# A change to a kernel

A Trainium2 kernel in raw Bass. Each change is traced through the code before it is run; then its result is given, and at the end why.

## The inputs

From the reference program:

~~~python
D_MODEL = 1024
BATCH = 1
SEQ = 1024
DEPTH = 2
N_MIXERS = 2
EPS = 1e-6
A_EXPAND = 2
A_WIDTH = A_EXPAND * D_MODEL
A_CHUNK = 128
A_HEADS = 16
A_HEAD_DIM = A_WIDTH // A_HEADS
B_GROUPS = ((128, 1), (512, 4), (2048, 16))
B_N_GROUPS = len(B_GROUPS)
B_HEADS = 16
B_HEAD_DIM = 64
B_WIDTH = B_HEADS * B_HEAD_DIM
B_QKV = B_N_GROUPS * 3 * B_WIDTH
B_TOTAL_HEADS = B_N_GROUPS * B_HEADS
REL_BUCKETS = 32
REL_EXACT = 8
REL_MAX_DISTANCE = 1024
N_A_LAYERS = (DEPTH + 1) // 2
N_B_LAYERS = DEPTH // 2
NEG_INF = -1e30
DEPTH_2 = 1
N_META = 16
CHUNK = 128
PAD = CHUNK - N_META
HEAD_DIM = 64
SB_HEADS = 4
SB_W = SB_HEADS * HEAD_DIM
SSD_HEADS = 8
SSD_W = SSD_HEADS * HEAD_DIM
SSD_GROUPS = 2
SSD_STATE = 128
SSD_CONV = 4
SSD_CONV_DIM = SSD_W + 2 * SSD_GROUPS * SSD_STATE
HG_HEADS = 4
HG_DK = 64
HG_DV = 64
HG_W = HG_HEADS * HG_DV
D_MIX = SB_W + SSD_W + HG_W
D_FF = 4 * D_MODEL
TINY = 1e-30
_first_inputs = second_inputs
_narrow_inputs = second_inputs
def setup_inputs(seed=0):
    out = dict(first_inputs(seed))
    for name, value in second_inputs(seed + 1).items():
        if name != "x":
            out[name + "_2"] = value
    return out
def setup_inputs(seed=0):
    import zlib
    import numpy as np
    out = dict(_drawn_inputs(seed))
    spreads = {}
    factors = {'ssd_D_2': 29.437}
    for name, (base, spread) in spreads.items():
        noise = np.random.default_rng([zlib.crc32(name.encode()), seed]).standard_normal(out[name].shape)
        drawn = base * np.exp(spread * noise) if base else spread * noise
        out[name] = jnp.asarray(drawn.astype(out[name].dtype))
    for name, factor in factors.items():
        out[name] = (out[name] * factor).astype(out[name].dtype)
    return out
~~~

## The kernel

This version passes the check below. Parts that the changes do not touch are left out, as marked.

~~~python
from contextlib import ExitStack
import numpy as np
import concourse.bass as bass
import concourse.mybir as mybir
F32 = mybir.dt.float32
F32R = mybir.dt.float32r
ACT = mybir.ActivationFunctionType
ALU = mybir.AluOpType
AX = mybir.AxisListType
P = 128
T = 1024
D = 1024
KT = D // P
EPS = 1e-6
HALF = 512
# ... lines 16 to 28 left out
    def ps(self, name, shape):
        return self.stack.enter_context(self.nc.psum_tensor(f"{self.name}_{name}", shape, F32))
    def sem(self, name):
        self.used.append(self.nc.alloc_semaphore(f"{self.name}_{name}"))
        return self.used[-1]
# ... lines 34 to 50 left out
        self.eng, self.sem, self.base, self.n = eng, sem, 0, 0
# ... lines 52 to 61 left out
        self.nc, self.raw, self.hi, self.lo, self.uses, self.ran = st.nc, [], [], [], [], []
# ... lines 63 to 95 left out
    def split(self, pe, b, n):
        pe.wait_ge(self.lo_done[b], self.uses[b] + n + 1)
    def upper(self, pe, b, n):
        pe.wait_ge(self.hi_done[b], self.uses[b] + n + 1)
    def products(self, out, b, act_hi, act_lo, cols, ks=range(KT)):
        for k in ks:
            w = slice(k * P, k * P + P)
            for m, (wp, ap) in enumerate(((self.hi, act_hi), (self.lo, act_hi), (self.hi, act_lo))):
                last = self.nc.tensor.matmul(out, wp[b][:, w], ap[:, k, cols],
                                             start=(k == 0 and m == 0), stop=(k == KT - 1 and m == 2))
        return last
META = 16
U_SQ, U_SK = 8, 10
A_HEADS = 16
GROUPS = ((1, 1024), (4, 256), (16, 64))
WINDOW = 64
B_HEADS = 16
B_PAIRS = B_HEADS // 2
VEC = 384
BV = 3 * VEC
FAR = 1e30
REL_BUCKETS = 32
# ... lines 118 to 124 left out
        return {n: tuple(st.sb(f"{n}_{part}", [P, KT // 2, HALF], F32R) for part in ("hi", "lo")) for n in names}
def half_tiles(nc, name):
    with Stage(nc, name) as st:
        return tuple(st.sb(part, [P, KT, HALF], F32R) for part in ("hi", "lo"))
# ... lines 129 to 131 left out
        first = st.sb("first", [P, KT * P])
# ... lines 133 to 138 left out
class Pairs:
# ... lines 140 to 143 left out
        self.hi = [st.sb(f"p_hi{i}", [P, HALF], F32R) for i in range(slots)]
        self.lo = [st.sb(f"p_lo{i}", [P, HALF], F32R) for i in range(slots)]
# ... lines 146 to 148 left out
        first, second = self.raws[j % 2]
# ... lines 150 to 158 left out
        first, second = self.raws[j % 2]
# ... lines 160 to 162 left out
        first, second = self.raws[j % 2]
# ... lines 164 to 166 left out
        first, second = self.raws[j % 2]
# ... lines 168 to 170 left out
        first, second = self.raws[j % 2]
# ... lines 172 to 188 left out
    def products(self, out, n, block, start, ks=range(KT // 2)):
        b = n % self.slots
        for k in ks:
            cols = slice(k * P, k * P + P)
            for m, (wp, ap) in enumerate(((self.hi, block[0]), (self.lo, block[0]), (self.hi, block[1]))):
# ... lines 194 to 200 stand in the diff
    halves = (first_half, second_half)
    with Stage(nc, "ag") as st:
# ... lines 203 to 205 left out
        blocks = dict(blocks)
        for name in ("b11", "t2"):
            blocks[name] = tuple(st.sb(f"{name}_{part}", [P, KT // 2, HALF], F32R) for part in ("hi", "lo"))
# ... lines 209 to 214 left out
            y_next = tuple(outs.sb(f"y_{part}", [P, KT, HALF], F32R) for part in ("hi", "lo"))
        vst = st.sb("vst", [P, 2, 4, KT, P])
        first, second, spare, v = over_w
# ... lines 218 to 222 left out
        gain = st.sb("gain", [P, KT])
# ... lines 224 to 228 left out
        inv_col = st.sb("inv_col", [P, KT])
# ... lines 230 to 236 stand in the diff
        s_norms = st.sem("norms_in")
        s_gain, s_eps, s_cst, s_lnp, s_hi, s_lo, s_sq, s_acc, s_tot, s_rms, s_icol, s_irow = (
            st.sem(n) for n in ("gain_in", "eps_s", "cst_in", "lnp_in", "hi_s", "lo_s", "sq_s", "acc_s", "tot_s", "rms_s", "icol_s", "irow_s"))
        s_bin_v, s_bmm, s_bv, s_bout, s_ev, s_ysq, s_yacc, s_ytot, s_yln, s_inv = (
# ... lines 241 to 245 left out
        s_xin = st.sems("x_again", 3)
# ... lines 247 to 252 stand in the diff
        passes = [(0, (0, 1, 2, 3)), (0, (7, 4, 5, 6))] + [(f, tuple(range(KT))) for f in range(1, 4)]
        v_units = [(f, ms, kp, pi) for pi, (f, ms) in enumerate(passes) for kp in range(4)]
        NV = len(v_units)
        v_pairs = NV // 2
        order, count = {}, 0
# ... lines 258 to 262 left out
        NO = len(outs)
        n_all = v_pairs + NO
# ... lines 265 to 287 left out
        hot, far, table = scr[0:REL_BUCKETS, 0:BV], scr[0:B_HEADS, BV:2 * BV], scr[0:REL_BUCKETS, 2 * BV:2 * BV + 3 * B_HEADS]
# ... lines 289 to 575 left out
        def _(pe):
# ... lines 577 to 668 left out
            def sums(h):
                pe.wait_ge(s_yacc, (KT - 2) * (h + 1))
                nc.tensor.matmul(total[:, :], ones, inv[:, halves[h]], start=True, stop=False)
                pe.wait_ge(s_ysq, KT * (h + 1))
                nc.tensor.matmul(total[:, :], ones, sq[1][:, :], start=False, stop=True).then_inc(s_ytot, 1)
            lower, upper = tuple(range(KT)), tuple(range(KT, H))
            for n in range(NO):
# ... lines 676 to 692 left out
                if n == KT:
                    sums(0)
# ... lines 695 to 701 stand in the diff
            dve.wait_ge(s_gain, 16)
# ... lines 703 to 908 left out
                nc.vector.scalar_tensor_tensor(x[:, k, first_half], nm[k % 2], norms["post0"][:, k:k + 1], x_kept[:, k, first_half],
                                               ALU.mult, ALU.add).then_inc(s_nx, 1)
# ... lines 911 to 920 left out
                nc.vector.scalar_tensor_tensor(x[:, k, first_half], x[:, k, first_half], norms["pre1"][:, k:k + 1], inv[:, first_half],
                                               ALU.mult, ALU.mult).then_inc(s_nxh, 1)
# ... lines 923 to 928 left out
            for n, (h, c) in enumerate(outs):
# ... lines 930 to 945 left out
                if 0 < c < KT - 1:
                    dve.wait_ge(s_ysq, KT * h + c + 1)
                    if c == 1:
                        nc.vector.tensor_tensor(inv[:, halves[h]], sq[0][:, :], sq[1][:, :], ALU.add).then_inc(s_yacc, 1)
                    else:
                        dve.wait_ge(s_yacc, (KT - 2) * h + c - 1)
                        nc.vector.tensor_tensor(inv[:, halves[h]], inv[:, halves[h]], sq[c % 2][:, :], ALU.add).then_inc(s_yacc, 1)
# ... lines 953 to 957 left out
                if n >= KT + 6:
# ... lines 959 to 964 stand in the diff
            pool.dma_start(hot, a["hot"]).then_inc(s_bin_v, 16)
            pool.dma_start(far, a["far"]).then_inc(s_bin_v, 16)
            pool.dma_start(table, a["rel_bias"]).then_inc(s_bin_v, 16)
            pool.wait_ge(s_bv, 3)
            for gr in range(3):
                pool.dma_start(vecs[gr * B_HEADS:(gr + 1) * B_HEADS, :], far[:, gr * VEC:(gr + 1) * VEC]).then_inc(s_bout, 16)
            pool.wait_ge(s_bout, 48)
            for gr in range(3):
                for h in range(0, B_HEADS, 4):
                    pool.dma_start(tiles[gr * B_HEADS + h:gr * B_HEADS + h + 4, :, :],
                                   bass.AP(vecs.tensor, (gr * B_HEADS + h) * VEC + P - 1, [[VEC, 4], [-1, P], [1, 2 * P]])).then_inc(s_bout, 16)
# ... lines 976 to 981 left out
        first, second = raws
# ... lines 983 to 985 left out
        self.hi, self.lo = [r[0] for r in ring], [r[1] for r in ring]
# ... lines 987 to 989 left out
        before = self.N * (j - 1)
# ... lines 991 to 1042 left out
    def products(self, out, n, block, start, ks):
        b = n % self.slots
        for k in ks:
            cols = slice(k * P, k * P + P)
            for m, (wp, ap) in enumerate(((self.hi, block[0]), (self.lo, block[0]), (self.hi, block[1]))):
                last = self.nc.tensor.matmul(out, wp[b][:, cols], ap[:, k, :], start=start and k == 0 and m == 0,
                                             stop=k == KT // 2 - 1 and m == 2, skip_group_check=True)
        return last
BIAS_TILES = (3, 2, 1)
def attention_tiles(nc):
    with Stage(nc, "at") as st:
# ... lines 1054 to 1057 left out
        last = [[st.sb(f"bias2{h}", [P, P])] for h in range(2)]
        logit = [st.sb(f"logit{b}", [P, 2, 256]) for b in range(2)]
# ... lines 1060 to 1067 stand in the diff
    width = (256, 256, 128)
    with Stage(nc, "da") as st:
        q_odd, k_odd, v, bias, logit, p, pt = over_yo
# ... lines 1071 to 1073 left out
        x_again = over_same_bytes(nc, "da_y", [P, KT, T])
        blocks = dict(blocks)
        for name in ("t2", "t3", "b22"):
            blocks[name] = tuple(st.sb(f"{name}_{part}", [P, KT // 2, HALF], F32R) for part in ("hi", "lo"))
        k_even = st.sb("k_even", [P, T + 2 * WINDOW])
        o = st.sb("o", [P, tiles, P])
        before = st.sb("before", [P, tiles, P])
# ... lines 1081 to 1089 left out
        top = st.sb("top", [P, tiles, 2])
# ... lines 1091 to 1095 left out
        gain = st.sb("gain", [P, KT])
# ... lines 1097 to 1100 left out
        halves = [slice(h * HALF, h * HALF + HALF) for h in range(2)]
# ... lines 1102 to 1106 left out
        ysq = [v_new[0][:, hs] for hs in halves]
# ... lines 1108 to 1114 stand in the diff
        out_bank, tr_bank, turned = (bx, by, bz, bv), (tr, pv, qk[0]), ((tr, pv), qk)
        v_w = [[lo[:, :, 256 * u + P * i:256 * u + P * i + P] for i in range(2)] for u in range(2)]
        b12 = [lo[:, 4 * i:4 * i + 4, second_half] for i in range(2)]
        (s_vt, s_vts, s_v8, s_v9, s_qk, s_max, s_exp, s_t, s_pt, s_pv, s_rden, s_o, s_keep, s_bias, s_odma, s_pads, s_zero, s_l, s_ldma, s_dln) = (
            st.sem(x) for x in ("vt", "vts", "v8", "v9", "qk_s", "max", "exp", "t", "pt_s", "pv_s", "rden_s", "o_s", "keep", "bias_s", "odma", "pads", "zero", "l", "ldma", "den_ln"))
        s_ident, s_eps, s_m, s_xp, s_sq, s_acc, s_tot, s_ln, s_inv, s_kept, s_xh, s_hi, s_lo, s_std, s_out = (
            st.sem(x) for x in ("ident_in", "eps_s", "m_s", "xp", "sq_s", "acc_s", "tot_s", "ln_s", "inv_s", "kept", "xh", "hi_s", "lo_s", "std_mm", "std_out"))
        s_sums, s_bhi, s_blo, s_xc, s_zc, s_n2, s_n3, s_c11, s_c12, s_c21, s_c22 = (
            st.sem(x) for x in ("sums", "block_hi", "block_lo", "x_copy", "z_copy", "n2_s", "n3_s", "c11_s", "c12_s", "c21_s", "c22_s"))
        s_lnd, s_share, s_lns, s_merge, s_before, s_stored, s_yt = (
# ... lines 1125 to 1130 stand in the diff
        pairs = []
# ... lines 1132 to 1166 left out
        use = lambda j: (j % 2, 2 + (j - 8) // 2)
# ... lines 1168 to 1336 left out
        def _(act):
# ... lines 1338 to 1412 left out
            def sums(b):
                act.wait_ge(s_merge, MERGE * b + 5)
                nc.scalar.activation(lns[:, :, :], wsum[:, :, :], ACT.Ln).then_inc(s_lns, 1)
# ... lines 1416 to 1482 left out
            def rms(out, total, sem, n, done_sem=None):
                nc.scalar.activation(out, total, ACT.Ln, bias=eps[:, :], scale=1.0 / D).then_inc(sem, 1)
                act.wait_ge(sem, n)
                last = nc.scalar.activation(out, out, ACT.Exp, scale=-0.5)
                if done_sem is not None:
                    last.then_inc(done_sem, 1)
            def split(j):
                b, n = use(j)
                w.split_hi(act, b, n, free=(seven.multiplied, NB - 2 + 2 * (j == 8)) if j < 10 else (w.multiplied[b], w.ran[b] + (j - 8) // 2))
# ... lines 1492 to 1518 left out
            for j in range(8, 24):
# ... lines 1520 to 1523 left out
                if j == 17:
                    act.wait_ge(s_ytot, 1)
# ... lines 1526 to 1531 left out
                nc.scalar.activation(yo[:, c, halves[h]], out_bank[j % 4][:, :], ACT.Copy).then_inc(s_ev, 1)
                if c >= 2:
                    act.wait_ge(s_yacc, 6 * h + max(1, c - 2))
# ... lines 1535 to 1547 stand in the diff
                b = u % 2
                for k in ks:
                    ws = slice(k * P, k * P + P)
                    wp = (w.hi[b][:, ws], w.lo[b][:, ws]) if u < 2 else (v_w[b][0][:, k, :], v_w[b][1][:, k, :])
                    ap = blocks["b11" if k < 4 else "b21"] if h == 0 else b12 if k < 4 else blocks["b22"]
                    for m, (x, y) in enumerate(((0, 0), (1, 0), (0, 1))):
                        last = nc.tensor.matmul((early_bank, late_bank)[h][u][:, :], wp[x], ap[y][:, k % 4, :], start=k == 0 and m == 0,
                                                stop=k == KT - 1 and m == 2, skip_group_check=True)
                    if k == KT - 1:
# ... lines 1557 to 1563 stand in the diff
                    first_products(u, 0, range(4, KT))
# ... lines 1565 to 1665 left out
            def sums(h):
                pe.wait_ge(s_yacc, 6 * h + 6)
                nc.tensor.matmul(tr_bank[h][:, :], ones, yacc[:, halves[h]], start=True, stop=False)
                pe.wait_ge(s_ysq, KT * h + KT)
                nc.tensor.matmul(tr_bank[h][:, :], ones, ysq[1], start=False, stop=True).then_inc(s_ytot, 1)
# ... lines 1671 to 1693 left out
            for j in range(10, 24):
# ... lines 1695 to 1699 left out
                wait(pe, s_ysq, j - 11)
                h = out_of(j)[0]
                b_out(j, h, order, j == 16).then_inc(w.multiplied[j % 2], 1)
# ... lines 1703 to 1712 stand in the diff
            def old_x(k):
                wait(dve, s_xp, k - 1)
                nc.vector.tensor_tensor(m_x[k % 2], yo[:, k, second_half], inv[:, second_half], ALU.mult).then_inc(s_m, 1)
# ... lines 1716 to 1718 left out
            def total(k):
# ... lines 1720 to 1967 left out
            def next_lower(k):
# ... lines 1969 to 1975 stand in the diff
                    nc.vector.tensor_tensor(xacc[:, :], xsq[0], xsq[1], ALU.add).then_inc(s_xacc, 1)
                elif k > 1:
                    dve.wait_ge(s_xacc, k - 1)
                    nc.vector.tensor_tensor(xacc[:, :], xacc[:, :], xsq[k % 2], ALU.add).then_inc(s_xacc, 1)
            for j in range(8, 24):
# ... lines 1981 to 1991 left out
                if 0 < c < KT - 1:
                    dve.wait_ge(s_ysq, KT * h + c + 1)
                    if c == 1:
                        nc.vector.tensor_tensor(yacc[:, halves[h]], ysq[0], ysq[1], ALU.add).then_inc(s_yacc, 1)
                    else:
# ... lines 1997 to 2002 stand in the diff
META = 16
LM = T + META
PIECES = ((0, 352), (352, 696), (696, LM))
U_Z, U_HQ, U_HG, U_SQ, U_SK, U_SV, U_X, U_DT, U_HF, U_HI = 0, 4, 6, 8, 10, 12, 14, 22, 23, 25
N_UNITS = 27
SB_HEADS, HD = 4, 64
SSD_HEADS, GH = 8, 4
NCH = L2 // P
FIRST = 5
# ... lines 2012 to 2017 left out
        self.nc, self.proj, self.conv, self.o_cat, self.first, self.count = st.nc, proj, conv, o_cat, first, count
        self.k, self.t, self.cst = keep, tile, cst
        self.lead = 1 if first == 0 else 0
        self.phases = [(i, ph) for i in range(count) for ph in (self.LEAD_PHASES if i < self.lead else range(self.PHASES))]
        self.pX, self.pB, self.pA, self.pO = bank
# ... lines 2023 to 2035 left out
        first = i < self.lead
# ... lines 2037 to 2053 left out
        nc, t, ident, upto = self.nc, self.t, self.cst["ident"], self.cst["upto"]
# ... lines 2055 to 2129 left out
        heads = lambda bank: bank[:, :].rearrange("p (h d) -> p h d", h=SSD_HEADS)
# ... lines 2131 to 2181 left out
            link(nc.vector.tensor_tensor(by_group, by_group, self.spread(t["rms"], GH * HD), ALU.mult))
            nc.vector.tensor_tensor(by_group, by_group, self.k["gn"].rearrange("p (g w) -> p g w", g=2), ALU.mult).then_inc(self.s_out, 1)
def stick_steps():
    steps = []
    for qb in range(2):
        t0 = 1 + 4 * qb
        for kt in range(t0 + 3, -1, -1):
            first = max(kt, t0)
# ... lines 2190 to 2202 left out
def stick_tiles(nc):
# ... lines 2204 to 2210 stand in the diff
    DT, apart = 6, 20
# ... lines 2212 to 2229 left out
    neg_tri, neg_ones, neg, blocks = (cst[n] for n in ("neg_suffix", "neg_ones", "not_before", "block64"))
    with Stage(nc, "pr") as st:
        heads, (acc_lo, tri_r, ones_r) = heads
# ... lines 2233 to 2245 left out
        late, late_in = slice(META + HALF, LM), slice(HALF, T)
# ... lines 2247 to 2249 left out
        total = st.sb("total", [P, LM])
# ... lines 2251 to 2256 left out
        post = st.sb("post", [P, KT])
        pre = st.sb("pre", [P, KT])
# ... lines 2259 to 2266 stand in the diff
        by_unit = lambda t: t[:, :].rearrange("p (u t) -> p u t", t=P)
        head = lambda t: t[:, :].rearrange("p (h d) -> p h d", d=HD)
        small = sd_tile["small"]
        sd_tile = dict(sd_tile, seg=[by_unit(e[0]), by_unit(e[1])], x=head(sp_[0]), xdt=head(sp_[1]), xw=head(wt[0]), y=head(wt[1]), yd=head(acc),
                       xbc0=total[:, 0:8 * P].rearrange("p (u t) -> p u t", t=P), ss=small[:, 0:2], lnm=small[:, 2:4], rms=small[:, 4:6])
# ... lines 2272 to 2278 stand in the diff
            st.sem(n) for n in ("mm", "ev_s", "psq", "blk", "pb_s", "r_s", "nrm_s", "vt_s", "cm", "ce_exp", "ce_ln", "ce_s", "out_s", "chain_c"))
# ... lines 2280 to 2394 left out
        def _(act):
# ... lines 2396 to 2510 left out
            def phase(k):
# ... lines 2512 to 2517 left out
                if k == hg_from + 3:
                    act.wait_ge(h_dist, 1)
                    nc.scalar.activation(hg["dist"][:, :, :, :], hg["dist"][:, :, :, :], ACT.Exp).then_inc(h_ed, 1)
# ... lines 2521 to 2524 left out
# ... lines 2525 to 2533 stand in the diff
                    for j in (1, 2):
                        c0, c1 = PIECES[j]
# ... lines 2536 to 2539 left out
            nc.tensor.matmul(pb[:, :], ones, total[:, late], start=True, stop=True).then_inc(s_tot, 1)
            pe.wait_ge(s_table, 16)
            def piece(p, ks=range(KT)):
                u, j = p // 3, p % 3
                c0, c1 = PIECES[j]
# ... lines 2545 to 2551 stand in the diff
# ... lines 2552 to 2638 left out
        def _(dve):
# ... lines 2640 to 2822 left out
            def sums(c):
                f, soft, key, logf, cum = hg["raw"][1][:, 4:6, :] if c else hg["f0"][:, :, :], hg["soft"][:, :, :], hg["key"][c][:, :, :], hg["logf"], hg["cum"]
                n, links = 2 - c, 0 if c else 2
                dve.wait_ge(h_soft, n)
                wait(dve, h_end, n - 1)
                wait(dve, h_cum, n - 1)
                wait(dve, h_dist, n - 1)
                nc.vector.scalar_tensor_tensor(key, f, 0.0, soft, ALU.max, ALU.add).then_inc(h_lk, 1)
                nc.vector.scalar_tensor_tensor(logf[:, :, :], f, 0.0, soft, ALU.min, ALU.subtract).then_inc(h_c, 1)
                dve.wait_ge(h_c, links + 1)
                nc.vector.tensor_scalar(logf[:, :, :], logf[:, :, :], LN_TINY, None, ALU.max).then_inc(h_c, 1)
                dve.wait_ge(h_c, links + 2)
                if c == 0:
                    nc.vector.memset(logf[:, :, 0:P - META], 0.0).then_inc(h_c, 1)
                    dve.wait_ge(h_c, 5)
                for hp in range(2):
                    last = nc.vector.tensor_tensor_scan(cum[:, hp, :], ones, logf[:, hp, :], 0.0, ALU.mult, ALU.add)
                last.then_inc(h_cum, 1)
            def distances():
                dve.wait_ge(h_cum, 1)
                flat = hg["cum"][:, :, :].rearrange("p h t -> p (h t)")
                for l in range(LEVELS):
                    B = 2 << l
# ... lines 2846 to 2859 left out
            def phase(k):
# ... lines 2861 to 2878 left out
                if k == hg_from + 7:
                    key = hg["key"][0]
                    dve.wait_ge(h_key, 2)
                    nc.vector.memset(key[:, :, 0:P - META], 0.0).then_inc(h_kz, 1)
                    dve.wait_ge(h_kz, 1)
                    dve.wait_ge(h_end, 2)
                    nc.vector.tensor_tensor(hg["kend"][0][:, :, :], hg["kend"][0][:, :, :], key[:, :, :], ALU.mult).then_inc(h_done, 1)
                    dve.wait_ge(h_done, 1)
            drive(dve, piece, slot, phase)
# ... lines 2888 to 2894 stand in the diff
        mag, soft, logf, cum = (hg[name] for name in ("mag", "soft", "logf", "cum"))
        qe = [st.sb("qe0", [P, 2, P]), hg["qe"]]
# ... lines 2897 to 2914 left out
        ss = st.sb("ss", [P, 4])
# ... lines 2916 to 2925 stand in the diff
        s_gate, s_gg, s_ftr, s_fhi, s_flo, s_dhi = (st.sem(v) for v in ("gate_s", "gate_gain", "rows_tr", "rows_hi", "rows_lo", "rows_hi_dve"))
# ... lines 2927 to 3118 left out
        def _(dve):
            chain, chain_o = Chain(dve, s_c), Chain(dve, s_co)
            nc.vector.memset(state[:, :, :], 0.0).then_inc(s_state, 1)
            def sums(n, b):
                chain.start(n - 2, 2)
                dve.wait_ge(s_soft, n - 1)
                wait(dve, s_sc, 2 * (n - 2))
                wait(dve, s_end, n - 2)
                nc.vector.scalar_tensor_tensor(key[b][:, :, :], raw[b][:, 4:6, :], 0.0, soft[:, :, :], ALU.max, ALU.add).then_inc(s_lk, 1)
                chain.link(nc.vector.scalar_tensor_tensor(logf[:, :, :], raw[b][:, 4:6, :], 0.0, soft[:, :, :], ALU.min, ALU.subtract))
                chain.link(nc.vector.tensor_scalar(logf[:, :, :], logf[:, :, :], LN_TINY, None, ALU.max))
                for hp in range(2):
                    last = nc.vector.tensor_tensor_scan(cum[:, hp, :], one, logf[:, hp, :], 0.0, ALU.mult, ALU.add)
                last.then_inc(s_cum, 1)
            def distances(n):
# ... lines 3134 to 3136 left out
                for l in range(LEVELS):
                    B = 2 << l
# ... lines 3139 to 3209 left out
class Hgrn:
    PHASES = 8
    def __init__(self, st, proj, o_cat, keep, tile, bank, cst, first, count):
        self.nc, self.proj, self.o_cat, self.first, self.count = st.nc, proj, o_cat, first, count
        self.k, self.t, self.cst = keep, tile, cst
        self.sc, self.pT, self.pO, self.pS, self.pG = bank
# ... lines 3216 to 3236 left out
        nc, t, ident = self.nc, self.t, self.cst["ident"]
# ... lines 3238 to 3326 left out
    def dve(self, dve, i, ph):
# ... lines 3328 to 3344 left out
        if ph == 1:
            dve.wait_ge(self.s_cum, i + 1)
            wait(dve, self.s_dqk, i)
            for l in range(LEVELS):
                B = 2 << l
# ... lines 3350 to 3387 left out
        if ph == 7:
            dve.wait_ge(self.s_op, i + 1)
            wait(dve, self.s_left, 16 * i)
            nc.vector.tensor_copy(t["o"], self.pO[:, 0:2 * P].rearrange("p (h d) -> p h d", d=HD)).then_inc(self.s_o, 1)
            dve.wait_ge(self.s_o, i + 1)
            link(nc.vector.tensor_tensor(t["osq"], t["o"], t["o"], ALU.mult))
# ... lines 3394 to 3400 stand in the diff
    mlp = [[(kind, h, qr, i) for qr in range(quarters) for kind in ("up", "down") for i in range(KT)] for h in range(2)]
# ... lines 3402 to 3407 left out
    count = NCH - first
# ... lines 3409 to 3411 left out
    with Stage(nc, "om") as st:
# ... lines 3413 to 3418 left out
        gain = st.sb("gain", [P, KT])
# ... lines 3420 to 3430 left out
        hg_tile = dict(raw=room("raw", 8, P), masked=room("masked", LEVELS + 1, P), one=room("one", P), prob=[room(f"prob{x}", P) for x in range(4)],
                       qe=sd_tile["bt"], add=sd_tile["cbm"], dist=level(hi_f, 0), dq=level(hi_f, 2 * P), dk=level(lo_f, 0), tm=tok(free[0][7]),
                       o=head(free[1][7][:, 0:2 * P]), osq=head(free[1][7][:, 2 * P:]), ss=small[:, 6:10], ln=small[:, 10:14], rr=small[:, 14:18])
# ... lines 3434 to 3440 stand in the diff
        s_o = st.sems("o_in", tiles // 2)
        (s_gain, s_eps, s_tr, s_hi, s_lo, s_ev, s_sq, s_acc, s_tot, s_ln, s_inv, s_hi2, s_lo2, s_hh, s_hl, s_done) = (
# ... lines 3443 to 3446 left out
        tr_bank = lambda g: bank[g % 6]
# ... lines 3448 to 3483 left out
            def split(n):
                if n < NU:
                    w.split_hi(act, n % 2, n // 2)
# ... lines 3487 to 3574 left out
            def split(n):
                if n < NU:
                    w.split_lo(dve, n % 2, n // 2)
# ... lines 3578 to 3651 left out
def build(nc, a, out):
    vhat = nc.dram_tensor("vhat", [A_HEADS, P, KT, P], F32).ap()
    vecs = nc.dram_tensor("vecs", [len(GROUPS) * B_HEADS, VEC], F32).ap()
    tiles = nc.dram_tensor("bias_tiles", [len(GROUPS) * B_HEADS, P, 2 * P], F32).ap()
    o_dram = nc.dram_tensor("o_groups", [len(GROUPS), T, D], F32).ap()
    lse_dram = nc.dram_tensor("lse_groups", [len(GROUPS), T, B_HEADS], F32).ap()
    proj = nc.dram_tensor("proj", [N_UNITS, P, L2], F32).ap()
    conv = nc.dram_tensor("conv", [8, P, L2], F32).ap()
    o_cat = nc.dram_tensor("o_cat", [T, D], F32).ap()
    x_dram = nc.dram_tensor("x_again", [P, KT, T], F32).ap()
    y_dram = nc.dram_tensor("y_rows", [A_HEADS, P, HALF], F32).ap()
    where = constants()[1]
    late = where["neg_suffix"][0]
    total = sum(n for _, n in where.values())
    with Stage(nc, "all") as top:
        ident = top.sb("ident", [P, P])[:, :]
# ... lines 3668 to 3673 stand in the diff
        next_blocks = block_tiles(nc, "na", ("b11", "b21"))
        hi = top.sb("hi", [P, KT, LM], F32R)
        x_kept = over_same_bytes(nc, "x_kept", [P, KT, LM])[:, :, META:]
# ... lines 3677 to 3679 left out
        lo = top.sb("lo", [P, KT, LM], F32R)
        hi_t, lo_t, inv_t = hi[:, :, META:], lo[:, :, META:], inv[:, 0:T]
        lead = [t[:, :, 0:META] for t in (hi, lo)]
        over_w = pair_tiles(nc)
        w = Stream(top, 2)
        y_of["raw"] = over_same_bytes(nc, "y_raw", [P, A_HEADS, HALF])
        over_yo = attention_tiles(nc)
# ... lines 3687 to 3701 stand in the diff
            keep = {name: st.sb(name, shape).ap() for name, shape in shapes.items()}
            with Stage(nc, "hp") as hp:
                heads = stick_tiles(nc)
                hg = dict(raw=[hp.sb(f"raw{b}", [P, 8, P]) for b in range(2)])
# ... lines 3706 to 3715 stand in the diff
def by_feature(x):
# ... lines 3717 to 3733 left out
    q, k, vv, z, xs, bm, cm, dt, hq, hf_, hi_, hg = np.split(w2, cut, axis=1)
# ... lines 3735 to 3740 left out
    lead = np.concatenate([np.zeros((P - 16, D), np.float32), v["meta_tokens_2"]], 0)
# ... lines 3742 to 3771 left out
~~~

## The check

Each version is built for the chip and then run in the instruction-level simulator with its race detector on. The run must end, and the outputs must be finite and agree with the reference within bounds. A version can fail by a data race, a semaphore race, a deadlock, NaN or inf, wrong values, a read of memory that it has not written, or a refusal by the build. The simulator fills memory that was never written with NaN and refuses most reads of bytes that still belong to an earlier tile.

## Change 1, to the kernel above

~~~diff
--- before.py
+++ after.py
@@ -194,7 +194,7 @@
                 last = self.nc.tensor.matmul(out, wp[b][:, cols], ap[:, k, :], start=start and k == 0 and m == 0,
                                              stop=k == KT // 2 - 1 and m == 2, skip_group_check=True)
         return last
-def gmlp(nc, a, w, hi, lo, x_kept, inv, vhat, y_dram, x_out, vecs, tiles, ident, ones, yo, norms, blocks, next_blocks, y_of, over_w):
+def gmlp(nc, shared, a, w, hi, lo, x_kept, inv, vhat, y_dram, x_out, vecs, tiles, ident, ones, yo, norms, blocks, next_blocks, y_of, over_w):
     H = A_HEADS
     x = yo
     first_half, second_half = slice(0, HALF), slice(HALF, T)
@@ -230,7 +230,7 @@
         rstd = st.sb("rstd", [P, KT])
         shift = st.sb("shift", [P, KT])
         eps = st.sb("eps", [P, 1])
-        bank = [st.ps(f"bank{i}", [P, HALF]) for i in range(8)]
+        bank = shared + [st.ps(f"bank{i}", [P, HALF]) for i in range(4)]
         bx, by, bz, bw = (b[:, :] for b in bank[0:4])
         z, sg, cs, total = bank[0:4], bank[4:6], bank[6], bank[7]
         s_x = st.sems("x_in", KT)
@@ -247,6 +247,7 @@
         s_xn, s_sums, s_bhi, s_blo = (st.sem(n) for n in ("xn_s", "sums_s", "block_hi", "block_lo"))
         s_x11, s_n, s_c11, s_c12, s_c21, s_c22, s_gu = (st.sem(n) for n in ("x11_s", "n_s", "c11_s", "c12_s", "c21_s", "c22_s", "gu_s"))
         s_late, s_yhi, s_ylo = (st.sem(n) for n in ("late_in", "yhi_s", "ylo_s"))
+        s_nmm = st.sem("next_mm")
         s_nm, s_nx, s_nsq, s_nacc, s_ntot, s_nln, s_ninv, s_nout, s_nxh, s_nbhi, s_nblo = (
             st.sem(n) for n in ("next_m", "next_x", "next_sq", "next_acc", "next_tot", "next_ln", "next_inv", "next_out", "next_xh", "next_bhi", "next_blo"))
         block = st.block()
@@ -695,7 +696,19 @@
                 if n == KT + 5:
                     pe.wait_ge(s_nacc, KT - 1)
                     nc.tensor.matmul(cs[:, :], ones, nacc, start=True, stop=True).then_inc(s_ntot, 1)
+            def next_product(u, read):
+                pe.wait_ge(s_ysq, read)
+                w.split(pe, u, n_all)
+                for k in range(KT // 2):
+                    ws_ = slice(k * P, k * P + P)
+                    for m, (wp, xp) in enumerate(((w.hi, 0), (w.lo, 0), (w.hi, 1))):
+                        last = nc.tensor.matmul(z[2 * u][:, :], wp[u][:, ws_], next_blocks[0][xp][:, k, :], start=k == 0 and m == 0, stop=False,
+                                                skip_group_check=True)
+                last.then_inc(s_nmm, 1)
+            pe.wait_ge(s_nblo, 2)
+            next_product(0, NO - 3)
             sums(1)
+            next_product(1, NO - 1)
         @block.vector
         def _(dve):
             nc.vector.memset(eps[:, :], EPS).then_inc(s_eps, 1)
@@ -959,6 +972,7 @@
                     for k in range(4 * (n - KT - 6), 4 * (n - KT - 5)):
                         next_norm(k)
                     next_lo(n - KT - 6)
+            dve.wait_ge(s_nmm, 2)
         @block.gpsimd
         def _(pool):
             pool.wait_ge(s_yout, 16 * H)
@@ -1060,8 +1074,8 @@
         p = [st.sb(f"p{b}", [P, 2, 256]) for b in range(2)]
         pt = [st.sb(f"pt{b}", [P, 512]) for b in range(2)]
         return q, k_, v, (near, near, last), logit, p, pt
-def dilated_attention(nc, a_in, w, hi, lo, x_kept, yo, over_yo, over_w, blocks, inv, inv_post, x_out, bias_dram, o_dram, lse_dram, lead, lead_sum, ident,
-                      ones, post, pre):
+def dilated_attention(nc, shared, a_in, w, hi, lo, x_kept, yo, over_yo, over_w, blocks, inv, inv_post, x_out, bias_dram, o_dram, lse_dram, lead, lead_sum, ident,
+                      ones, post, pre, with_lead):
     turns = 3 * B_PAIRS
     tiles = T // P
     SUB = 12
@@ -1108,7 +1122,7 @@
         yacc = whole(o)
         slot = [q_even[:, :], k_even[:, 0:T], v_new[0][:, 0:T], v_new[1][:, 0:T], yo[:, KT - 1, :], whole(o), q_even[:, :], k_even[:, 0:T]]
         n2, n3 = inv[:, first_half], inv[:, second_half]
-        bx, by, bz, bv = (st.ps(f"b{n}", [P, HALF]) for n in "xyzv")
+        bx, by, bz, bv = shared
         qk = [st.ps(f"qk{b}", [P, HALF]) for b in range(2)]
         tr, pv = st.ps("tr", [P, HALF]), st.ps("pv", [P, HALF])
         early_bank, late_bank = (bx, bz, bv, by), (*qk, tr, pv)
@@ -1125,6 +1139,7 @@
             st.sem(x) for x in ("lnd_s", "share_s", "lns_s", "merge", "before_in", "stored", "yt"))
         s_yb = st.sems("yb_in", KT - 1)
         s_th, s_gate, s_lse, s_y, s_hi2, s_lo2 = (st.sem(x) for x in ("th_s", "gate_s", "lse_s", "y_s", "hi2_s", "lo2_s"))
+        s_ylo, s_pre = st.sem("ylo"), st.sem("pre")
         s_ym, s_yx, s_yhi, s_xsq, s_xacc, s_xtot, s_xln = (st.sem(x) for x in ("ym", "yx", "yhi", "xsq", "xacc", "xtot", "xln"))
         s_x, s_meta, s_mg, s_mhi, s_msq, s_ev, s_ysq, s_yacc, s_ytot, s_yln, s_ydone = (
             st.sem(x) for x in ("x_again", "meta_in", "meta_s", "meta_hi", "meta_sq", "y_out", "ysq_s", "yacc_s", "ytot_s", "yln_s", "ydone"))
@@ -1535,13 +1550,13 @@
                 elif h:
                     act.wait_ge(s_ytot, h)
                 nc.scalar.activation(ysq[b], out_bank[j % 4][:, :], ACT.Square).then_inc(s_ysq, 1)
+            split(25)
+            act.wait_ge(s_ytot, 2)
+            rms(inv_post[:, halves[1]], tr_bank[1][:, :], s_yln, 2, s_ydone)
             act.wait_ge(s_xtot, 1)
             rms(inv_post[:, halves[0]], tr_bank[0][:, :], s_xln, 1)
             act.wait_ge(s_xtot, 2)
             rms(inv[:, 0:META], tr_bank[2][:, 0:META], s_xln, 2)
-            act.wait_ge(s_ytot, 2)
-            rms(inv_post[:, halves[1]], tr_bank[1][:, :], s_yln, 2, s_ydone)
-            split(25)
         @block.tensor
         def _(pe):
             def first_products(u, h, ks):
@@ -1557,7 +1572,9 @@
                         last.then_inc(s_std, 1)
             for u in range(4):
                 w.split(pe, u % 2, u // 2)
-                if u == 3:
+                if u < 2:
+                    first_products(u, 0, range(4, KT))
+                elif u == 3:
                     first_products(u, 0, range(4))
                     pe.wait_ge(s_acc, KT - 1)
                     nc.tensor.matmul(pv[:, :], ones, acc_x[:, :], start=True, stop=True).then_inc(s_tot, 1)
@@ -1703,10 +1720,19 @@
                 if j == 16:
                     pe.wait_ge(s_y, 16)
                     sums(0)
+            def next_product(j, read):
+                w.split(pe, *use(j))
+                pe.wait_ge(s_ysq, read)
+                for k in range(KT):
+                    pe.wait_ge(s_ylo, k + 1)
+                    last = w.products(out_bank[j - 24][:, 0:PIECES[0][1]], j % 2, *with_lead, slice(*PIECES[0]), range(k, k + 1))
+                last.then_inc(s_pre, 1)
+            next_product(24, 13)
+            sums(1)
             pe.wait_ge(s_xacc, KT - 1)
             nc.tensor.matmul(tr_bank[0][:, :], ones, xacc[:, :], start=True, stop=True).then_inc(s_xtot, 1)
             nc.tensor.matmul(tr_bank[2][:, 0:META], ones, lead_sum, start=True, stop=True).then_inc(s_xtot, 1)
-            sums(1)
+            next_product(25, 14)
         @block.vector
         def _(dve):
             nc.vector.memset(eps[:, :], EPS).then_inc(s_eps, 1)
@@ -1969,7 +1995,7 @@
                 dve.wait_ge(s_yx, k + 1)
                 dve.wait_ge(s_yhi, k + 1)
                 nc.vector.scalar_tensor_tensor(lo[:, k, halves[0]], yo[:, k, halves[0]], gain[:, k:k + 1], hi[:, k, halves[0]].bitcast(F32),
-                                               ALU.mult, ALU.subtract)
+                                               ALU.mult, ALU.subtract).then_inc(s_ylo, 1)
                 if k:
                     dve.wait_ge(s_xsq, k + 1)
                 if k == 1:
@@ -1997,6 +2023,7 @@
                         dve.wait_ge(s_yacc, 6 * h + c - 1)
                         nc.vector.tensor_tensor(yacc[:, halves[h]], yacc[:, halves[h]], ysq[c % 2], ALU.add).then_inc(s_yacc, 1)
             w.split_lo(dve, *use(25))
+            dve.wait_ge(s_pre, 2)
     w.passed((10, 10), (8, 8))
     return x_again
 L2 = T + P
@@ -2204,7 +2231,7 @@
     with Stage(nc, "hs") as st:
         heads = st.sb("heads", [P, 4, LM])
         return heads, (st.sb("acc_lo", [P, HALF], F32R), st.sb("tri", [P, P], F32R), st.sb("ones", [P, P], F32R))
-def projection_and_sticks(nc, a, w, hi, lo, inv, x, x_again, x_out, over_x, heads, hg, keep, table, cst, proj, conv, o_cat, ident, ones):
+def projection_and_sticks(nc, shared, a, w, hi, lo, inv, x, x_again, x_out, over_x, heads, hg, keep, table, cst, proj, conv, o_cat, ident, ones):
     units = [U_SQ, U_SK, U_SV, U_SQ + 1, U_SK + 1, U_SV + 1, U_DT] + list(range(U_X, U_X + 8)) + [U_Z, U_Z + 1, U_Z + 2, U_Z + 3,
              U_HQ, U_HQ + 1, U_HG, U_HG + 1, U_HF, U_HF + 1, U_HI, U_HI + 1]
     NU = len(units)
@@ -2259,8 +2286,8 @@
         eps = st.sb("eps", [P, 1])
         taps = st.sb("taps", [P, 2 * SB_HEADS, TAPS])
         cbias = st.sb("cbias", [P, 2 * SB_HEADS])
-        g = [st.ps(f"g{j}", [P, HALF]) for j in range(3)]
-        zb = [st.ps(f"zb{b}", [P, HALF]) for b in range(2)]
+        g = shared[0:3]
+        zb = [shared[3], st.ps("zb1", [P, HALF])]
         ob = [st.ps(f"ob{b}", [P, HALF]) for b in range(2)]
         pb = st.ps("pb", [P, HALF])
         par = st.sb("par_dt", [SSD_HEADS, 3])
@@ -2272,7 +2299,7 @@
         sd = Ssd(st, proj, conv, o_cat, keep, sd_tile, (zb[0], zb[1], ob, pb), cst, 0, FIRST)
         s_kept, s_sdp, s_dt, s_dte, s_dtt, s_dtc, s_dtm, s_dtx = (
             st.sem(n) for n in ("kept", "ssd_par", "dt_s", "dt_exp", "dt_tr", "dt_chunk", "dt_sum", "dt_cum"))
-        begin = (g, [zb[0], zb[1], ob[0]])
+        begin = ((g[0], g[2], zb[0]), (g[1], zb[1], ob[0]))
         (s_norm, s_par, s_table, s_m, s_xp, s_hi, s_lo, s_sq, s_acc0, s_tot, s_ln, s_inv, s_eps, s_zero, s_zout) = (
             st.sem(n) for n in ("norm", "par", "table_in", "m_s", "xp", "hi_s", "lo_s", "sq_s", "acc0", "tot_s", "ln_s", "inv_s", "eps_s", "zero_s", "zero_out"))
         (s_mm, s_ev, s_psq, s_blk, s_pb, s_r, s_nrm, s_vt, s_cm, s_cx, s_cl, s_ce, s_out, s_cc) = (
@@ -2525,9 +2552,6 @@
             drive(act, piece, slot, phase)
         @block.tensor
         def _(pe):
-            for u in range(2):
-                w.split(pe, u, 0)
-                w.products(begin[u][0][:, 0:PIECES[0][1]], u, hi, lo, slice(*PIECES[0]))
             for k in range(KT):
                 pe.wait_ge(s_lo, k + 1)
                 for u in range(2):
@@ -2545,7 +2569,7 @@
                 if ks[0] == 0:
                     if j == 0:
                         w.split(pe, u % 2, u // 2)
-                    pe.wait_ge(s_ev, (3 * (u - 1) if u > 2 else 0) + j + 1)
+                    pe.wait_ge(s_ev, 3 * (u - 1) + j + 1 if u > 2 else (1, 4, 2)[j])
                 last = w.products(g[j][:, 0:c1 - c0], u % 2, hi, lo, slice(c0, c1), ks)
                 if ks[-1] < KT - 1:
                     return
@@ -2888,7 +2912,7 @@
     w.passed((14, 13), (0, 0))
 LEVELS = 7
 LN_TINY = float(np.log(1e-30))
-def gated_recurrence(nc, w, proj, gain, cst, keep, count, hi, lo, hi_f, lo_f, x, x_in, o_cat, hg, one):
+def gated_recurrence(nc, shared, w, proj, gain, cst, keep, count, hi, lo, hi_f, lo_f, x, x_in, o_cat, hg, one):
     NL = LEVELS + 1
     with Stage(nc, "hg") as st:
         raw, key, ecum, kend = (hg[name] for name in ("raw", "key", "ecum", "kend"))
@@ -2916,10 +2940,7 @@
         ln = st.sb("ln", [P, 4])
         rr = st.sb("rr", [P, 4])
         sc = [st.ps(f"sc{h}", [P, NL * P]) for h in range(2)]
-        pT = st.ps("pT", [P, HALF])
-        pO = st.ps("pO", [P, HALF])
-        pF = st.ps("pF", [P, HALF])
-        pSG = st.ps("pSG", [P, HALF])
+        pT, pO, pF, pSG = shared
         pS, pG = pSG[:, 0:2 * P], pSG[:, 2 * P:4 * P]
         ident, levels, block64 = cst["ident"], cst["levels"], cst["block64"]
         s_raw, s_x, s_v0, s_rows = st.sems("raw_s", 2), st.sem("x_in"), st.sem("v0_in"), st.sem("rows_in")
@@ -3394,7 +3415,7 @@
             nc.vector.tensor_reduce(t["ss"], t["osq"], AX.X, ALU.add).then_inc(self.s_ss, 1)
         if ph == 8:
             self.output(dve, i)
-def output_and_mlp(nc, a, w, hi, lo, hi_f, lo_f, inv, x, proj, conv, o_cat, keep, cst, first, out):
+def output_and_mlp(nc, shared, a, w, hi, lo, hi_f, lo_f, inv, x, proj, conv, o_cat, keep, cst, first, out):
     tiles, quarters, pairs = T // P, 4, KT // 2
     ident, ones = cst["ident"], cst["ones"]
     halves = [slice(h * HALF, h * HALF + HALF) for h in range(2)]
@@ -3434,7 +3455,7 @@
         hg_tile.update((name, tok(free[1][k][:, 2 * P:])) for k, name in enumerate(("mag", "soft", "logf", "cum", "key", "ecum", "kend")))
         z = [st.ps(f"z{b}", [P, HALF]) for b in range(2)]
         two = st.ps("two", [P, 2 * HALF])
-        bank = [two[:, 0:HALF], two[:, HALF:]] + [st.ps(f"bank{i}", [P, HALF])[:, :] for i in range(4)]
+        bank = [two[:, 0:HALF], two[:, HALF:]] + [t[:, :] for t in shared]
         last_out = [at[outs[h][-1]] for h in range(2)]
         sd = Ssd(st, proj, conv, o_cat, keep, sd_tile, (bank[0], bank[1], bank[2:4], bank[5]), cst, first, count)
         hg = Hgrn(st, proj, o_cat, keep, hg_tile, (two[:, :], bank[2], bank[3], bank[4][:, 0:2 * P], bank[4][:, 2 * P:]), cst, first, count)
@@ -3668,6 +3689,7 @@
         ones = top.sb("ones", [P, P])[:, :]
         inv = top.sb("inv", [P, LM])
         lead_sum = top.sb("lead_sum", [P, META])
+        shared = [top.ps(f"bank{i}", [P, HALF]) for i in range(4)]
         hi_f = over_same_bytes(nc, "hi_f", [P, KT, LM])[:, :, META:]
         blocks = block_tiles(nc, "ba", ("t3", "b21"))
         y_of = {"mid": half_tiles(nc, "ym")}
@@ -3687,15 +3709,15 @@
         *over_x, dist1, dq1 = over_x_tiles(nc)
         x = yo = top.sb("yo", [P, KT, T])
         norms = {"post0": inv[:, T:T + KT], "pre1": inv[:, T + KT:T + 2 * KT]}
-        gmlp(nc, a, w, hi_t, lo_t, x_kept, inv_t, vhat, y_dram, x_dram, vecs, tiles, ident, ones, yo, norms, blocks,
+        gmlp(nc, shared, a, w, hi_t, lo_t, x_kept, inv_t, vhat, y_dram, x_dram, vecs, tiles, ident, ones, yo, norms, blocks,
              (next_blocks["b11"], next_blocks["b21"]), y_of, over_w)
         parts = (slice(0, HALF), slice(HALF, T))
         over_w = (w.raw, [(w.hi[b][:, c], w.lo[b][:, c]) for b in range(2) for c in parts])
         with Stage(nc, "mixers") as st:
             shapes = dict.fromkeys(("dt", "a", "cum", "ecum", "wend", "elast"), [P, NCH, SSD_HEADS])
             shapes.update(dsk=[P, SSD_HEADS], gn=[P, 2 * GH * HD], state=[P, 2, GH * HD], eps=[P, 1], hg_state=[P, 2, P], hg_gn=[P, 4 * HD])
-            x_again = dilated_attention(nc, a, w, hi_t, lo_t, x_kept, yo, over_yo, over_w, next_blocks, inv_t, inv[:, META:], x_dram, tiles, o_dram, lse_dram, lead,
-                                        lead_sum[:, :], ident, ones, norms["post0"], norms["pre1"])
+            x_again = dilated_attention(nc, shared, a, w, hi_t, lo_t, x_kept, yo, over_yo, over_w, next_blocks, inv_t, inv[:, META:], x_dram, tiles, o_dram, lse_dram, lead,
+                                        lead_sum[:, :], ident, ones, norms["post0"], norms["pre1"], (hi, lo))
             c = st.sb("cst", [P, total - late])
             cst = {name: c[:, at - late:at - late + n] for name, (at, n) in where.items() if at >= late}
             cst.update(ident=ident, ones=ones)
@@ -3706,10 +3728,10 @@
                 hg.update((n, hp.sb(n, [P, 2, P])) for n in ("mag", "soft", "logf", "cum"))
                 hg.update((n, [hp.sb(f"{n}{b}", [P, 2, P]) for b in range(2)]) for n in ("key", "ecum", "kend"))
                 hg.update(f0=hp.sb("f0", [P, 2, P]), qe=hp.sb("qe1", [P, 2, P]), dist=dist1, dq=dq1)
-                projection_and_sticks(nc, a, w, hi, lo, inv, x, x_again, x_dram, over_x, heads, hg, keep, (c[:, :], a["cst"][:, late:total]), cst, proj, conv,
+                projection_and_sticks(nc, shared, a, w, hi, lo, inv, x, x_again, x_dram, over_x, heads, hg, keep, (c[:, :], a["cst"][:, late:total]), cst, proj, conv,
                                       o_cat, ident, ones)
-                gated_recurrence(nc, w, proj, a["hg_gain"], cst, keep, FIRST, hi_t, lo_t, hi_f, x_kept, x, x_dram, o_cat, hg, ones)
-            output_and_mlp(nc, a, w, hi_t, lo_t, hi_f, x_kept, inv_t, x, proj, conv, o_cat, keep, cst, FIRST, out)
+                gated_recurrence(nc, shared, w, proj, a["hg_gain"], cst, keep, FIRST, hi_t, lo_t, hi_f, x_kept, x, x_dram, o_cat, hg, ones)
+            output_and_mlp(nc, shared, a, w, hi_t, lo_t, hi_f, x_kept, inv_t, x, proj, conv, o_cat, keep, cst, FIRST, out)
 def units(w):
     k, n = w.shape
     return w.reshape(k // P, P, n // P, P).transpose(2, 1, 0, 3).reshape(n // P, P, (k // P) * P)
~~~

### Trace

1. Hunks in order.
   - `gmlp` takes `shared`; `bank = shared +` four own banks. It gains `s_nmm`, and PE gains `next_product(0, NO - 3)` before `sums(1)` and `next_product(1, NO - 1)` after it, writing `z[0]` and `z[2]`. DVE ends on `s_nmm >= 2`.
   - `dilated_attention` takes `shared` and `with_lead`; `bx, by, bz, bv = shared`. `s_ylo` and `s_pre` are new. ACT's tail is reordered, PE's first units 0 and 1 run only `range(4, KT)`, and PE's tail gains products 24 and 25. `next_lower` increments `s_ylo`; DVE ends on `s_pre`.
   - `projection_and_sticks`: `g`, `zb[0]` come from `shared`, `begin` is rearranged, the piece 0 loop with its two `w.split` waits is removed, and the `s_ev` wait changes.
   - `gated_recurrence` and `output_and_mlp` take four banks from `shared`. `build` allocates `shared` and passes it and `(hi, lo)`.

2. PSUM space, 8 banks of 2 KiB. `gmlp`: 4 + 4 = 8. Attention: 4 + `qk` 2 + `tr`, `pv` = 8. Projection: 4 + `zb1` + `ob` 2 + `pb` = 8. Recurrence: `sc` is two tiles of 8·128·4 = 4 KiB, 4 banks, + 4 = 8. Last stage: `z` 2 + `two` 2 + 4 = 8. Every stage fits exactly. Each multi-bank tile starts after whole banks.

3. Does the partial sum land in the bank that is continued? `gmlp` writes `z[2 * u]`: u=0 in shared[0], u=1 in shared[2]. Attention has `early_bank = (bx, bz, bv, by)`, thus u=0 is shared[0], u=1 is shared[2]. They match. `next_product` runs k=0..3 with `start` at k=0, m=0 and no stop; `first_products(u, 0, range(4, KT))` never sees k=0, so no second start clears the bits. The operand for k<4, h=0 is `blocks["b11"]`, and `next_blocks[0]` is `next_blocks["b11"]`, the same tile. The three m terms are the same pairs, hi·hi, lo·hi, hi·lo.

4. Are `z[0]` and `z[2]` free in `gmlp`? There are 16 outputs. With a rotation over four banks, z[0] last holds output 12 and needs 13 squares: `NO - 3` = 13. z[2] last holds output 14 and needs 15: `NO - 1` = 15. The rotation line itself is left out, but both constants fit it. ScalarE is strict FIFO in the Trainium skill's account of the engine queues, and the square is the last printed reader in the sibling stage's pattern. `sums(1)` writes `total`, bank 7, so it opens no group in z[0] or z[2].

5. Is block b11 complete? PE waits `s_nblo >= 2`. DVE calls `next_lo(n - KT - 6)` for n=14 and n=15, two calls, one per block of four k. The increment inside is left out; two per call make 2 mean block b11. A hi half must exist before its lo is subtracted, which covers ACT's write.

6. Could `gmlp` now hang? PE waits for `next_lo(0)` and `w.split(pe, 0, n_all)` before issuing `sums(1)`. DVE reaches n=15 once output 15 exists, which PE has already issued. `sums(1)` would have to gate ACT's last block or the extra splits to close a cycle; those ACT lines are left out, so no printed line shows such a cycle. Index `n_all` is per slot: an output uses lower k in one slot and upper k in the other, so v_pairs + 16 uses pass and unit `n_all` is the next stage's unit 0, matching its `w.split(pe, u % 2, 0)`.

7. Do the weights survive the stage change? The early product increments just `s_nmm`, while the `s_std` count for unit 0 comes with its later half; no printed line overwrites `w.hi[0]` before that. They survive. DVE's wait for 2 keeps DVE in the stage until PE's two early products are done.

8. Attention tail. `out_bank[j - 24]`: j=24 gives bx, last used by j=20, output index 12, needing 13. j=25 gives by, last used by j=21, index 13, needing 14. Both arguments are right. `use(24)` = (0, 10), `use(25)` = (1, 10), and `w.passed((10, 10), ...)` makes these the projection's units 0 and 1. `begin[0][0]` = g[0] = bx and `begin[1][0]` = g[1] = by. The sums are found where they were left.

9. Operands: columns 0:352 of `hi`, `lo` are 16 lead and 336 body columns, all within the first 512. For tile k PE waits `s_ylo >= k + 1`; DVE increments it on the `lo` write after `dve.wait_ge(s_yhi, k + 1)`, so hi is ordered too. Lead columns: their writer is left out. The existing PE matmul on `lead_sum` follows only `s_xacc`, suggesting lead work lies earlier in DVE's stream, though that alone does not place it before `s_ylo` 1. This remains the open risk.

10. Deadlock in that tail? PE now wants `s_ylo` 8 before `sums(1)`. Previously it wanted `s_xacc` 7 before `sums(1)`, and `s_xacc` 7 comes after the k=7 `lo` write in `next_lower`. Nothing stronger is required. `split(24)` has its place in the unprinted loop; `split(25)` now precedes ACT's `s_ytot` 2 wait and asks for eight finished products in slot 1, namely j=9 to 23, all issued. DVE's `split_lo(use(25))` precedes its `s_pre` wait. PE then issues sums(1), xtot 1, xtot 2; ACT waits in the same sequence. No cycle.

11. ACT's reorder moves the write of `inv_post[:, halves[1]]`, columns 528..1040 of `inv`, before the xtot writes. That range includes `post0` and `pre1` at 1024..1040. Could a reader be overtaken? Reaching `s_ytot` 2 now passes `next_product(24)`, thus `s_ylo` 8, so all lower-half normalisation reads that feed lo are over. The write to `halves[0]` still waits for `s_xtot` 1. `s_yln` and `s_xln` are separate counters and keep their values 1, 2.

12. xtot writes tr_bank[0], while `sums(1)` writes tr_bank[1] = pv; different banks, order immaterial. `w.products` closes each group at k=7 within its own bank.

13. Projection. The removed waits covered lo_done for units 0 and 1; PE already met them in attention. The k loop still runs pieces 1, 2 in g[2], zb[0] and zb[1], ob[0]. Unit 2: g[0] freed by eviction 1, g[1] by unit 1's piece 0, eviction 4, g[2] by unit 0's piece 1, eviction 2: `(1, 4, 2)[j]` is exact. Unit 3, j=0: 3·2+1 = 7, unit 2's piece 0. Last unit 26: 75 + j + 1. zb[0] is now freed at eviction 3 rather than 4, so later users waiting for the old value are safe. Eviction's use of `begin[u][j]` is left out.

14. The other two stages merely receive handles or `t[:, :]` views as before. New semaphore names are unique in the printed lists of their stages.

15. Weighing: bank identity, starts, thresholds and slots all agree across three stages, and no printed line fails. The riskiest access is PE's read of `hi`/`lo` columns 0:352 inside attention, closed for the body by `.then_inc(s_ylo, 1)`, with the lead columns resting on unseen order. A pass is forecast.

Verdict before the run: it passes the check (chance of passing: 82 in 100).

### Result

The version passed the check.

## Why change 1 passed

A near version read memory that it had not written, or went out of bounds:

~~~text
RuntimeError: Attempt to read data for psum tensor da_bx (id: 9) accessed memory that's potentially conflicting with
  - ag_bank0 (line 30, 
~~~

From that version to this one (the hunks that bear on the fault; 7 others are left out):

~~~diff
--- before.py
+++ after.py
@@ -231,5 +231,5 @@
         shift = st.sb("shift", [P, KT])
         eps = st.sb("eps", [P, 1])
-        bank = [st.ps(f"bank{i}", [P, HALF]) for i in range(8)]
+        bank = shared + [st.ps(f"bank{i}", [P, HALF]) for i in range(4)]
         bx, by, bz, bw = (b[:, :] for b in bank[0:4])
         z, sg, cs, total = bank[0:4], bank[4:6], bank[6], bank[7]
@@ -1123,5 +1123,5 @@
         slot = [q_even[:, :], k_even[:, 0:T], v_new[0][:, 0:T], v_new[1][:, 0:T], yo[:, KT - 1, :], whole(o), q_even[:, :], k_even[:, 0:T]]
         n2, n3 = inv[:, first_half], inv[:, second_half]
-        bx, by, bz, bv = (st.ps(f"b{n}", [P, HALF]) for n in "xyzv")
+        bx, by, bz, bv = shared
         qk = [st.ps(f"qk{b}", [P, HALF]) for b in range(2)]
         tr, pv = st.ps("tr", [P, HALF]), st.ps("pv", [P, HALF])
@@ -2287,6 +2287,6 @@
         taps = st.sb("taps", [P, 2 * SB_HEADS, TAPS])
         cbias = st.sb("cbias", [P, 2 * SB_HEADS])
-        g = [st.ps(f"g{j}", [P, HALF]) for j in range(3)]
-        zb = [st.ps(f"zb{b}", [P, HALF]) for b in range(2)]
+        g = shared[0:3]
+        zb = [shared[3], st.ps("zb1", [P, HALF])]
         ob = [st.ps(f"ob{b}", [P, HALF]) for b in range(2)]
         pb = st.ps("pb", [P, HALF])
@@ -3693,4 +3690,5 @@
         inv = top.sb("inv", [P, LM])
         lead_sum = top.sb("lead_sum", [P, META])
+        shared = [top.ps(f"bank{i}", [P, HALF]) for i in range(4)]
         hi_f = over_same_bytes(nc, "hi_f", [P, KT, LM])[:, :, META:]
         blocks = block_tiles(nc, "ba", ("t3", "b21"))
@@ -3712,5 +3710,5 @@
         x = yo = top.sb("yo", [P, KT, T])
         norms = {"post0": inv[:, T:T + KT], "pre1": inv[:, T + KT:T + 2 * KT]}
-        gmlp(nc, a, w, hi_t, lo_t, x_kept, inv_t, vhat, y_dram, x_dram, vecs, tiles, ident, ones, yo, norms, blocks,
+        gmlp(nc, shared, a, w, hi_t, lo_t, x_kept, inv_t, vhat, y_dram, x_dram, vecs, tiles, ident, ones, yo, norms, blocks,
              (next_blocks["b11"], next_blocks["b21"]), y_of, over_w)
         parts = (slice(0, HALF), slice(HALF, T))
@@ -3719,5 +3717,5 @@
             shapes = dict.fromkeys(("dt", "a", "cum", "ecum", "wend", "elast"), [P, NCH, SSD_HEADS])
             shapes.update(dsk=[P, SSD_HEADS], gn=[P, 2 * GH * HD], state=[P, 2, GH * HD], eps=[P, 1], hg_state=[P, 2, P], hg_gn=[P, 4 * HD])
-            x_again = dilated_attention(nc, a, w, hi_t, lo_t, x_kept, yo, over_yo, over_w, next_blocks, inv_t, inv[:, META:], x_dram, tiles, o_dram, lse_dram, lead,
+            x_again = dilated_attention(nc, shared, a, w, hi_t, lo_t, x_kept, yo, over_yo, over_w, next_blocks, inv_t, inv[:, META:], x_dram, tiles, o_dram, lse_dram, lead,
                                         lead_sum[:, :], ident, ones, norms["post0"], norms["pre1"], (hi, lo))
             c = st.sb("cst", [P, total - late])
@@ -3731,8 +3729,8 @@
                 hg.update((n, [hp.sb(f"{n}{b}", [P, 2, P]) for b in range(2)]) for n in ("key", "ecum", "kend"))
                 hg.update(f0=hp.sb("f0", [P, 2, P]), qe=hp.sb("qe1", [P, 2, P]), dist=dist1, dq=dq1)
-                projection_and_sticks(nc, a, w, hi, lo, inv, x, x_again, x_dram, over_x, heads, hg, keep, (c[:, :], a["cst"][:, late:total]), cst, proj, conv,
+                projection_and_sticks(nc, shared, a, w, hi, lo, inv, x, x_again, x_dram, over_x, heads, hg, keep, (c[:, :], a["cst"][:, late:total]), cst, proj, conv,
                                       o_cat, ident, ones)
-                gated_recurrence(nc, w, proj, a["hg_gain"], cst, keep, FIRST, hi_t, lo_t, hi_f, x_kept, x, x_dram, o_cat, hg, ones)
-            output_and_mlp(nc, a, w, hi_t, lo_t, hi_f, x_kept, inv_t, x, proj, conv, o_cat, keep, cst, FIRST, out)
+                gated_recurrence(nc, shared, w, proj, a["hg_gain"], cst, keep, FIRST, hi_t, lo_t, hi_f, x_kept, x, x_dram, o_cat, hg, ones)
+            output_and_mlp(nc, shared, a, w, hi_t, lo_t, hi_f, x_kept, inv_t, x, proj, conv, o_cat, keep, cst, FIRST, out)
 def units(w):
     k, n = w.shape
~~~

The change leaves partial sums in PSUM across a stage boundary. `next_product` in `gmlp` writes k=0 to 3 into `z[2 * u]`. The attention stage then runs only `first_products(u, 0, range(4, KT))`, whose matmuls have no `start` and so must add to what is there.

This could break most easily on tile ownership. The line that keeps it right is `shared = [top.ps(f"bank{i}", [P, HALF]) for i in range(4)]`, with `bank = shared + ...` and `bx, by, bz, bv = shared`. Both stages then name the same tensor: `shared[0]` for u=0 and `shared[2]` for u=1. The same list serves the second handover, where `out_bank[0]` and `out_bank[1]` are `g[0]` and `g[1]`.

In the near version each stage allocated its own banks. Its message says a read of `da_bx` conflicts with `ag_bank0`, which are exactly `bx` and `z[0]` there. The reader is likely the first accumulating matmul of u=0; the message does not print the instruction.

The deciding rule is the check's: most reads of bytes that still belong to an earlier tile are refused. By the Trainium skill's PSUM page, data and `has_written` bits belong to physical PSUM. If both names had one address, the sum would probably be intact on a chip (not run).

The trace in hindsight. The forecast was right. Steps 3 and 8 decided it: shared[0] and shared[2], then bx = g[0] and by = g[1], with no second `start` for k from 4 on.

The trace did not say that one shared allocation also satisfies the checker's ownership rule, and step 15 put the largest risk on the `hi`/`lo` read instead.

Recounted and holding: 8 banks per stage, 13 and 15 squares in `gmlp`, 13 and 14 in attention, columns 528 to 1040, evictions `(1, 4, 2)`.

Steps 4, 5, 6, 9, 10 and 13 leaned on left-out lines: bank rotation, `next_lo`, use counts, the lead columns' writer, `split(24)` and the eviction. The pass settles the lead-column and hang doubts for the simulator only.

To carry over. When an accumulation group is begun in one stage and continued in another, check that both stages use the same PSUM tensor object, not two allocations that may share an address, and that the continued part issues no second `start`.
